# A change to a kernel

A Trainium2 kernel in raw Bass. Each change is traced through the code before it is run; then its result is given, and at the end why.

## The inputs

From the reference program:

~~~python
D_MODEL = 2048
BATCH = 1
SEQ = 256
DEPTH = 1
MEM_LEN = 256
A_HEADS = 6
A_HEAD_DIM = 128
A_KV_RANK = 256
IDX_HEADS = 16
IDX_DIM = 64
TOPK_MAX = 256
Q_BLOCK = 128
B_HEADS = 12
B_KV_HEADS = 2
B_HEAD_DIM = 64
WINDOW = 128
BAND_BLOCK = 128
C_HEADS = 4
C_HEAD_DIM = 128
NUM_BUCKETS = 32
MAX_DISTANCE = 128
EPS = 1e-6
A_WIDTH = A_HEADS * A_HEAD_DIM
B_WIDTH = B_HEADS * B_HEAD_DIM
B_KV_WIDTH = B_KV_HEADS * B_HEAD_DIM
C_WIDTH = C_HEADS * C_HEAD_DIM
N_BRANCH = 3
IN_SIZES = (A_WIDTH, A_KV_RANK, IDX_HEADS * IDX_DIM, IDX_DIM, IDX_HEADS, A_WIDTH,
            B_WIDTH, B_KV_WIDTH, B_KV_WIDTH, B_WIDTH,
            C_WIDTH, C_WIDTH,
            N_BRANCH * D_MODEL)
IN_COLS = sum(IN_SIZES)
N_META = 16
POOL_WIDTH = D_MODEL // 2
POOL_WINDOWS = (2, 4, 8, 16)
N_POOL_GROUPS = len(POOL_WINDOWS)
POOL_GROUP_DIM = POOL_WIDTH // N_POOL_GROUPS
CONV_WIDTH = D_MODEL // 2
CONV_KERNEL = 31
D_FF = 4 * D_MODEL
IN_COLS_2 = POOL_WIDTH + 2 * CONV_WIDTH + 2 * D_MODEL
def setup_inputs(seed=0):
    out = dict(first_inputs(seed))
    for name, value in second_inputs(seed + 1).items():
        if name != "x":
            out[name + "_2"] = value
    return out
def setup_inputs(seed=0):
    import zlib
    import numpy as np
    out = dict(_drawn_inputs(seed))
    spreads = {}
    factors = {'norm_g': 2.907,
     'kv_norm_g': 8.0,
     'idx_k_ln_g': 4.277,
     'idx_k_ln_b': 7.786,
     'q_norm_a': 8.0,
     'k_norm_a': 8.0,
     'q_norm_b': 8.0,
     'k_norm_b': 8.0,
     'sinks_b': 200.0,
     'mem_norm_g': 8.0,
     'q_norm_c': 8.0,
     'k_norm_c': 8.0,
     'gate_bias': 8.0,
     'b_dw_2': 200.0,
     'conv_ln_b_2': 200.0,
     'meta_2': 6.211,
     'g_pre_mix_2': 8.0,
     'pool_scale_2': 8.0,
     'conv_ln_g_2': 64.0,
     'g_post_mix_2': 8.0,
     'g_pre_mlp_2': 8.0,
     'g_post_mlp_2': 8.0}
    for name, (base, spread) in spreads.items():
        noise = np.random.default_rng([zlib.crc32(name.encode()), seed]).standard_normal(out[name].shape)
        drawn = base * np.exp(spread * noise) if base else spread * noise
        out[name] = __import__('jax').numpy.asarray(drawn.astype(out[name].dtype))
    for name, factor in factors.items():
        out[name] = (out[name] * factor).astype(out[name].dtype)
    return out
~~~

## The kernel

This version passes the check below. Parts that the changes do not touch are left out, as marked.

~~~python
import math
from contextlib import ExitStack
import numpy as np
import concourse.bass as bass
from concourse import mybir
F32 = mybir.dt.float32
F32R = mybir.dt.float32r
ALU = mybir.AluOpType
ACT = mybir.ActivationFunctionType
AX = mybir.AxisListType.X
P = 128
D = 2048
KT = D // P
T = 256
META = 16
TM = T + META
A_HEADS, B_HEADS, C_HEADS = 6, 12, 4
IDX_HEADS, IDX_DIM, B_DIM = 16, 64, 64
# ... lines 19 to 30 left out
ROW = 512
SLAB = 4
STAGES = 8
COPIES = 16
PAIRS = 4
# ... lines 36 to 75 left out
def repeat(eng, count, unroll, body, chain=None, links=0):
# ... lines 77 to 92 left out
    def __init__(self, w, col0, slabs, rhs, ready=None, width=None, cols=GROUP, stride=GROUP, row0=0, rows=None, fine=False):
        self.w, self.col0, self.slabs, self.rhs, self.width, self.cols, self.stride, self.row0 = w, col0, slabs, rhs, width, cols, stride, row0
        self.ready, self.rows, self.by_rows, self.fine = ready, rows, cols == ROW, fine
class Job:
    def __init__(self, steps, parts, unroll, by_tile=0, in_turns=False):
        self.steps, self.parts, self.unroll, self.by_tile = steps, parts, unroll, by_tile
# ... lines 99 to 102 left out
        self.S = len(self.pieces)
# ... lines 104 to 113 left out
def build(nc, A, out):
    ctx = ExitStack()
    with ctx:
# ... lines 117 to 125 left out
        stage_rows = at("stage_rows", 0, [P, STAGES, 2, ROW])
        high_rows = at("high_rows", 32, [P, PAIRS, 2, ROW], F32R)
        low_rows = at("low_rows", 48, [P, PAIRS, 2, ROW], F32R)
        params = at("params", 64, [P, PARAMS])
        ident = at("ident", 66, [P, P])
# ... lines 131 to 138 left out
        Z = 85
        hT = at("hT", Z, [P, KT, 2, T], F32R)
        late = at("late", Z + 32, [P, 26, T])
        mem_pair = at("mem_pair", Z + 32, [P, KT, 2, T], F32R)
        bkv = at("bkv", Z + 58, [P, 2, 2 * P])
        mem_in = at("mem_in", Z + 64, [P, 2, D])
# ... lines 145 to 204 left out
        aux = ctx.enter_context(nc.psum_tensor("aux", [P, 4, 512], F32))
# ... lines 206 to 222 left out
        landed = [sem(f"landed{s}") for s in range(STAGES)]
        issued, high_done, split_done, used, acc_free = sem("issued"), sem("high_done"), sem("split_done"), sem("used"), sem("acc_free")
        act_link, dve_link, pool_link = sem("act_link"), sem("dve_link"), sem("pool_link")
        S = {}
        def s(name):
            if name not in S:
                S[name] = sem(name)
            return S[name]
        starts = bucket_starts()
        A = {n: (v[0] if v.shape[0] == 1 else v) for n, v in A.items()}
        def column(name, k=0):
            return params[:, COL[name] + k:COL[name] + k + 1]
        RS = {"x": 0, "mem": 2, "ik": 4, "ck": 6, "aq": 14, "ckv": 26, "ak": 28, "cq": 40, "bq": 48, "bk": 72}
# ... lines 236 to 244 left out
        INDEX_AT = {"early": {21: 0, 22: 2, 25: 4, 26: 6, 29: 8, 30: 10}, "late": {0: 12, 1: 14}}
        TOPK_AT = {n: r for r, n in enumerate((3, 5, 6, 8, 9, 11, 12, 14))}
        HEADS = [("A", h) for h in range(A_HEADS)] + [("C", h) for h in range(C_HEADS)] + [("B", h) for h in range(B_HEADS)]
# ... lines 248 to 254 stand in the diff
        META_AT = 4
        UP_B, HEADS_END = 11, 44
        MERGED_AT = {"w_up_b": {UP_B * r + 12: r for r in range(3)}, "w_o": {1: 3}}
        RESIDUAL_AT = {"w_o": {8 * r + 9: r for r in range(3)}, "glu_in": {0: 3}}
        SQUARES_AT = {8: 0, 16: 1, 24: 2, 31: 3}
# ... lines 260 to 269 stand in the diff
            return table.get(n - lag)
        def head_cols(kind, t):
            if kind == "C":
                return t * T, (t + 1) * T
# ... lines 274 to 296 left out
        class Tokens:
            def __init__(self, pair, first):
                self.pair, self.first = pair, first
            def __getitem__(self, at):
                _, k, half, cols = at
                return self.pair[:, k, half, self.first + cols.start:self.first + cols.stop]
        def by_rows(w, col0, slabs, lhs, ready=None):
# ... lines 304 to 315 left out
        for w, b, slabs, before in (("w_up_a", 0, 3, 0), ("w_up_c", 2, 2, 3), ("w_up_b", 1, 3, 5)):
# ... lines 317 to 339 left out
        for name, job in order:
# ... lines 341 to 344 left out
        def load_slab(sp, job, i, u, idx):
            step = i * job.unroll + u
            n, n_static = job.slab(i, u, idx)
            p, _, k, kt, _ = job.pieces[idx]
            slot = n_static % STAGES
            sp.wait_ge(split_done, n + 1)
            sp.sem_inc(issued, 1)
            rows = slice((p.row0 + k) * P, (p.row0 + k + kt) * P)
            src = p.w[rows, bass.ds(p.col0 + step * p.stride, p.cols)] if p.stride else p.w[POOL_ORDER[step], :, :]
            sp.dma_start((stage_rows if p.by_rows else stage)[:, slot, 0:kt, 0:p.cols], src.rearrange("(k p) n -> p k n", p=P)).then_inc(landed[slot], 16)
        def round_high(act, job, i, u, idx):
# ... lines 356 to 358 left out
            act.wait_ge(landed[slot], 16 * (n_static // STAGES + 1) + i * (16 * (job.unroll * job.S // STAGES)))
            act.wait_ge(used, n + 1)
            src, high = (stage_rows, high_rows) if p.by_rows else (stage, w_high)
            act.activation(high[:, pr, 0:kt, 0:p.cols], src[:, slot, 0:kt, 0:p.cols], ACT.Copy).then_inc(high_done, 1)
        def subtract_low(dve, job, i, u, idx):
# ... lines 364 to 366 left out
            dve.wait_ge(high_done, n + 1)
            src, high, low = (stage_rows, high_rows, low_rows) if p.by_rows else (stage, w_high, w_low)
            dve.tensor_tensor(low[:, pr, 0:kt, 0:p.cols], src[:, slot, 0:kt, 0:p.cols],
                              high[:, pr, 0:kt, 0:p.cols].bitcast(F32), ALU.subtract).then_inc(split_done, 1)
        def stream(eng, split, name, body=None, chain=None, links=0, beside=None, lead=None, hold=0, at_once=False):
            job = jobs[name]
            tail = -(-PAIRS // job.S)
            def step(i, u, known):
                for idx, (_, part, _, _, last) in enumerate(job.pieces):
                    ahead = u * job.S + idx + PAIRS
# ... lines 377 to 383 left out
                    elif known:
                        n = job.slab0 + i * job.unroll * job.S + ahead
                        if n < len(stream_of_slabs):
                            j2, s2, idx2 = stream_of_slabs[n]
                            split(eng, j2, s2 // j2.unroll, s2 % j2.unroll, idx2)
                    else:
                        split(eng, job, i, ahead // job.S, ahead % job.S)
                    if last and body and not at_once:
                        body(i, u, part)
                    if beside:
                        beside((i * job.unroll + u) * job.S + idx)
            count = job.steps - tail
            looped = 0 if beside or count // job.unroll < 2 else count // job.unroll * job.unroll
            if looped:
                repeat(eng, looped, job.unroll, lambda i, u: step(i, u, False), chain, links * job.unroll)
            for n in range(looped, job.steps):
                step(n // job.unroll, n % job.unroll, True)
        def by_tile(pe, job, i, u):
            pieces = list(enumerate(job.pieces))[-job.by_tile:]
            for t in range(2):
                for idx, (p, part, k0, kt, _) in pieces:
                    n, n_static = job.slab(i, u, idx)
                    pr = n_static % PAIRS
                    _, bank, _ = job.group(i, u, part)
                    if t == 0:
                        if p.ready:
                            name, before = p.ready
                            pe.wait_ge(s(name), before + (k0 + kt + 1) // 2)
                        pe.wait_ge(split_done, STAGES + n + 1)
                    bk = acc[:, 2 * bank + t, 0:p.cols]
                    for k in range(kt):
                        final = k0 + k == sum(p.slabs) - 1
                        high, low = high_rows[:, pr, k, 0:p.cols], low_rows[:, pr, k, 0:p.cols]
                        x_high, x_low = (p.rows[:, k0 + k, half, t * P:(t + 1) * P] for half in range(2))
                        pe.matmul(bk, x_high, high, start=False, stop=False)
                        pe.matmul(bk, x_high, low, start=False, stop=False)
                        mm = pe.matmul(bk, x_low, high, start=False, stop=final)
                    if t == 1:
# ... lines 422 to 428 stand in the diff
                        by_tile(pe, job, i, u)
                    continue
                n, n_static = job.slab(i, u, idx)
                g, bank, _ = job.group(i, u, part)
                if k0 == 0:
# ... lines 434 to 444 stand in the diff
                        bk = acc[:, 2 * bank + t, 0:p.cols]
                        x_high, x_low = (p.rows[:, k0 + k, half, t * P:(t + 1) * P] for half in range(2))
                        pe.matmul(bk, x_high, high, start=first, stop=False)
                        pe.matmul(bk, x_high, low, start=False, stop=False)
                        mm = pe.matmul(bk, x_low, high, start=False, stop=final)
                for ks, j in [(range(a, min(a + (2 if halved else kt), kt)), j) for a in range(0, kt, 2 if halved else kt)
                              for j in range(0 if p.rows else p.cols // P)]:
                    bk = acc[:, 2 * bank + j, :]
                    if halved and j == 0:
                        name, before = p.ready
# ... lines 455 to 457 left out
                    if p.width:
                        for k in ks:
                            first, final = k0 + k == 0, last and k == kt - 1
                            a, b = p.rhs(k0 + k if p.stride else 2 * POOL_ORDER[u] + k)
                            dst = bk[:, 0:p.width]
                            pe.matmul(dst, tile(w_high, k), b, start=first, stop=False)
                            pe.matmul(dst, tile(w_low, k), a, start=False, stop=False)
                            mm = pe.matmul(dst, tile(w_high, k), a, start=False, stop=final)
# ... lines 466 to 471 left out
                    for k in ks[1 if opened else 0:]:
                        mm = pe.matmul(bk, tile(w_high, k), p.rhs(k0 + k)[0], start=False, stop=last and k == kt - 1, skip_group_check=True)
                mm.then_inc(used, 1)
                if beside:
                    beside((i * job.unroll + u) * job.S + idx)
        def group_done(eng, job, i, u, part=0):
# ... lines 478 to 486 left out
        def _(sp):
# ... lines 488 to 490 left out
            def load_rows(group, members, name_of_sem):
                at_row = 0
                for name, n in members:
                    sp.dma_start(prow[at_row:at_row + n, group, :], rows(name)).then_inc(s(name_of_sem), 16)
                    at_row += n
                return at_row
            def other_params():
                at_row = load_rows(1, ROWS1, "params_in")
                for name in HALF_ROWS:
                    for half in range(2):
                        sp.dma_start(prow[at_row:at_row + 1, 1, half * 64:half * 64 + 64], A[name].rearrange("(a n) -> a n", a=1)).then_inc(s("params_in"), 16)
                    at_row += 1
                taps = A["w_dw_2"].rearrange("t (c n) -> (t c) n", n=P)
                for half in range(2):
                    sp.dma_start(prow[0:DW_ROWS // 2, 2 + half, :], taps[half * DW_ROWS // 2:(half + 1) * DW_ROWS // 2, :]).then_inc(s("params_in"), 16)
                sp.dma_start(relb[:], A["rel_bias"]).then_inc(s("params_in"), 16)
                sp.dma_start(sinks, A["sinks_b"].partition_broadcast(P)).then_inc(s("sinks_in"), 16)
            x_of_rows = A["x"][0] if A["x"].shape[0] == 1 else A["x"]
            for name in names:
                job = jobs[name]
# ... lines 511 to 517 stand in the diff
                            for c in X_AFTER[n]:
                                cols = slice(c * 512, (c + 1) * 512)
                                sp.dma_start(x_in[:, :, cols], xr[:, cols].rearrange("(t p) d -> p t d", p=P)).then_inc(s("x_in"), 16)
                        if n == 9:
                            other_params()
                    continue
                repeat(sp, job.steps, job.unroll, lambda i, u: [load_slab(sp, job, i, u, idx) for idx in range(job.S)])
            for e in range(8):
                t, r = e // 4, e % 4
                sp.wait_ge(s("rows_ready"), e + 1)
                sp.dma_start(out[0, t * P:(t + 1) * P, r * ROW:(r + 1) * ROW], y_rows[:, t, r * ROW:(r + 1) * ROW]).then_inc(s("stored"), 16)
            sp.wait_ge(s("stored"), 16 * 8)
        @block.gpsimd
        def _(pool):
            link = Chain(pool, pool_link)
            link(pool.memset(ones[:], 1.0))
            pool.sem_inc(s("ones_made"), 1)
            link(pool.memset(ident[:], 0.0))
            link(pool.affine_select(out=ident[:], in_=ident[:], compare_op=ALU.not_equal, fill=1.0, base=0,
                                    pattern=[[-1, P]], channel_multiplier=1))
            pool.sem_inc(s("ident_made"), 1)
# ... lines 539 to 542 left out
            pool.sem_inc(s("consts"), 1)
# ... lines 544 to 550 left out
            for r in range(P // COPIES):
                first = r * COPIES
                pool.wait_ge(used, PAIRS + jobs["early"].slab0 + READ_AT + 2 * r)
                pool.dma_start(toep[first:first + COPIES, :, :],
                               bass.AP(bias_dram, P - 1 - first, [[3 * P - 1, COPIES], [3 * P * COPIES, NB], [1, T]])).then_inc(s("toep_in"), 16)
# ... lines 556 to 604 left out
            for q, g in enumerate(POOL_ORDER):
# ... lines 606 to 615 left out
                pool.sem_inc(s("windowed"), 1)
# ... lines 617 to 620 left out
            for e in range(6):
                r, t = e // 2, e % 2
                v = y_rows[:, t, r * ROW:(r + 1) * ROW]
                pool.wait_ge(s("row_squared"), e + 1)
                pool.tensor_tensor(v, v, gain_rows[:, r * ROW:(r + 1) * ROW], ALU.mult).then_inc(s("y_scaled"), 1)
        @block.scalar
        def _(act):
            def rounding(name, body=None, beside=None, at_once=False):
# ... lines 629 to 635 stand in the diff
                act.activation(r, r, ACT.Sqrt).then_inc(s("chain_root"), 1)
            def chain_root(c):
                a, b = CHAINS[c]
# ... lines 639 to 645 stand in the diff
            def row_squares(src, kind, t, done):
# ... lines 647 to 657 stand in the diff
                act.wait_ge(s("chain_done"), 2)
                act.wait_ge(acc_free, 2 + group)
                for t in range(2):
                    act.activation(dst[:, t, :], banks[:, t, :], ACT.Copy, scale=rs_col("mem", t)).then_inc(s("mem_rows"), 1)
# ... lines 662 to 668 stand in the diff
                    if n == 5:
                        act.wait_ge(s("x_in"), 64)
                    else:
                        act.wait_ge(s("input_squared"), 1)
                    row_squares(x_in, "x", n - 5, "input_squared")
                if n == 7:
                    chain_root(0)
                if n in (8, 9):
# ... lines 677 to 683 stand in the diff
                    act.wait_ge(s("params_copied"), 5)
                if 10 <= n < 14:
                    for q in (2 * (n - 10), 2 * (n - 10) + 1):
# ... lines 687 to 693 left out
            stream(act, round_high, "mem_kv", beside=beside_mem, lead=lead_mem)
# ... lines 695 to 725 left out
            def index_steps(name, n):
                first = stages(INDEX_AT[name], n, 0)
# ... lines 728 to 732 left out
            def head_steps(name, n):
                unit = stages(TURN_AT[name], n, 0)
                if unit is not None:
# ... lines 736 to 745 left out
                    act.activation(dst, turned_banks[:, 0:w], ACT.Copy).then_inc(s("probs_copied"), len(unit))
# ... lines 747 to 762 left out
            def turned_keys(dst, bank, gain, turned, count, done):
                act.wait_ge(s(turned), count)
                act.activation(dst, aux[:, bank, :].rearrange("p (a t) -> p a t", a=2), ACT.Copy, scale=gain).then_inc(s(done), 1)
            def beside_early(n):
# ... lines 767 to 777 left out
                if n == 17:
                    for a in range(2):
                        act.activation(ckv_pair[:, a, 0, :], early[:, E_CKV + a, :], ACT.Copy, scale=column("kv_norm_g", a)).then_inc(s("ckv_high"), 1)
# ... lines 781 to 783 left out
            def kv_body(i, u, part):
# ... lines 785 to 790 left out
                for t in range(2):
                    act.activation(kv_rows[:, t, r * ROW:(r + 1) * ROW], banks[:, t, :], ACT.Copy, scale=rs_col("ckv", t)).then_inc(s("kv_rows"), 1)
# ... lines 793 to 864 left out
            def high_scaled(pair, q, bank, first_col, gain, turned_sem, done):
                act.wait_ge(s(turned_sem), q + 1)
                for a in range(2):
                    k = 2 * q + a
                    act.activation(pair[:, k, 0, first_col:first_col + T], aux[:, bank, a * T:(a + 1) * T], ACT.Copy,
                                   scale=column(gain, k)).then_inc(s(done), 1)
# ... lines 871 to 888 left out
                head_steps("w_up_c", n)
            gate_groups("w_up_a", 0, 3, lambda n: head_steps("w_up_a", n))
            gate_groups("w_up_c", 4, 5, beside_up_c)
# ... lines 892 to 933 left out
            def layer_norm_steps(n):
# ... lines 935 to 944 left out
                if q is not None:
                    act.wait_ge(s("conv_scaled"), q + 1)
                    for k in (2 * q, 2 * q + 1):
                        act.activation(square[:, q % 2, (k % 2) * T:(k % 2 + 1) * T], conv[:, k, :], ACT.Sigmoid,
                                       bias=column("conv_ln_b_2", k), scale=column("conv_ln_g_2", k)).then_inc(s("conv_sig"), 1)
                        act.wait_ge(s("conv_sig"), k + 1)
                        act.activation(conv[:, k, :], conv[:, k, :], ACT.Identity,
                                       bias=column("conv_ln_b_2", k), scale=column("conv_ln_g_2", k)).then_inc(s("conv_affine"), 1)
            def conv_high(q):
# ... lines 954 to 956 left out
                act.activation(conv_pair[:, 2 * q:2 * q + 2, 0, :], conv[:, 2 * q:2 * q + 2, :], ACT.Copy).then_inc(s("conv_high"), 1)
            def sigmoid_rows(dst, banks, done, count):
                for t in range(2):
                    act.activation(dst[t], banks[:, t, :], ACT.Sigmoid, scale=rs_1[:, t:t + 1]).then_inc(s(done), 1)
                act.wait_ge(s(done), count)
                act.sem_inc(acc_free, 1)
            def gate_b_body(i, u, part):
                r = 4 * i + u
                banks, group = group_done(act, jobs["conv_gates"], i, u, part)
                if part == 1:
                    for a in range(2):
                        k = 2 * POOL_ORDER[r] + a
                        act.activation(y_pair[:, k, 0, :], banks[:, a, 0:T], ACT.Copy, scale=column("pool_scale_2", k)).then_inc(s("y_high"), 1)
# ... lines 970 to 991 left out
            def mixed_squares(banks, r, t):
# ... lines 993 to 995 left out
                act.activation(square[:, t, 0:ROW], banks[:, t, :], ACT.Square, accum_out=sums_2[:, t, r:r + 1]).then_inc(s("mix_squared"), 1)
# ... lines 997 to 1019 left out
            stream(act, round_high, "w_o_2", mixed_body, beside=beside_wo_2, lead=last_mixed)
# ... lines 1021 to 1025 left out
            def square_residual(n):
                if n < 8:
# ... lines 1028 to 1030 left out
                    act.activation(square[:, t, 0:ROW], h_rows[:, t, r * ROW:(r + 1) * ROW], ACT.Square,
                                   accum_out=sums_3[:, t, r:r + 1]).then_inc(s("h2_squared"), 1)
            def last_down(i, u, part):
                r = 2 * i + u
                for t in range(2):
# ... lines 1036 to 1039 left out
                    act.activation(square[:, e % 2, 0:ROW], y_rows[:, t, r * ROW:(r + 1) * ROW], ACT.Square,
                                   accum_out=row_sums[:, t, r:r + 1]).then_inc(s("row_squared"), 1)
                    if r == 3:
                        act.wait_ge(s("chain_var"), 11 + t)
                        act.activation(out_rs[:, t:t + 1], out_rs[:, t:t + 1], ACT.Sqrt).then_inc(s("chain_root"), 1)
            for q in range(4):
                rounding(f"w_up{q}", beside=square_residual if q == 0 else None)
# ... lines 1047 to 1057 stand in the diff
                for _ in range(count):
                    pe.transpose(aux[:, bank, P:2 * P], ident[:], ident[:])
            pe.sem_inc(used, PAIRS)
            pe.wait_ge(s("ident_made"), 1)
            keep_running(5, 2)
            pe.wait_ge(s("consts"), 1)
            pe.wait_ge(s("params0_in"), 16 * len(ROWS0))
            pe.transpose(aux[:, 3, 0:N0], prow[0:N0, 0, :], ident[0:N0, 0:N0]).then_inc(s("params_turned"), 1)
            def turn_unit(src, q, first):
                if q >= 4:
                    pe.wait_ge(s("pair_ready"), first + q - 3)
                for a in range(2):
                    k = 2 * q + a
# ... lines 1071 to 1082 stand in the diff
                        pe.wait_ge(s(f"mem_in{q // 2}"), 16)
                    turn_unit(mem_in, q, 0)
                if n == 9:
                    pe.wait_ge(s("pair_ready"), 8)
                    pe.wait_ge(s("params_in"), 16 * (len(ROWS1) + 2 * len(HALF_ROWS) + 3))
                    for q, (c0, w) in enumerate(PARAM_GROUPS[1:]):
                        pe.transpose(aux[:, 3, q * P:q * P + w], prow[0:w, 1 + q, :], ident[0:w, 0:w])
                    pe.transpose(aux[0:NB, 3, 3 * P:3 * P + BUCKETS], relb[:], ident[0:BUCKETS, 0:BUCKETS]).then_inc(s("params_turned"), 1)
                if 10 <= n < 14:
                    if n == 10:
                        pe.wait_ge(s("x_scaled"), 2)
                    for q in (2 * (n - 10), 2 * (n - 10) + 1):
# ... lines 1095 to 1101 stand in the diff
                    head_sums(i)
            def head_sums(i):
                kind, r = SQUARED[i]
# ... lines 1105 to 1110 left out
                for t in range(2):
                    for a in range(1 if kind == "ik" else 2):
                        v = square[:, i % 2, a * T + t * P:a * T + (t + 1) * P]
                        if kind == "ik":
                            mm = pe.matmul(aux[:, 1, base + t:base + t + 1], v[0:IDX_DIM, :], ones[0:IDX_DIM, 0:1], start=True, stop=True)
                        elif kind == "ckv":
                            mm = pe.matmul(aux[:, 1, base + t:base + t + 1], v, ones[:, 0:1], start=(a == 0), stop=(a == 1))
                        elif kind == "bq":
                            c = base + t * B_HEADS + 2 * (2 * r + a)
                            mm = pe.matmul(aux[:, 1, c:c + 2], v, halves[:], start=True, stop=True)
                        else:
                            c = base + t * (A_HEADS if kind == "aq" else C_HEADS) + 2 * r + a
                            mm = pe.matmul(aux[:, 1, c:c + 1], v, ones[:, 0:1], start=True, stop=True)
                mm.then_inc(s("summed"), 1)
            def turn_keys(rows, bank, p, done):
                for a in range(2):
                    h = 2 * p + a
                    for t in range(2):
                        mm = pe.transpose(aux[:, bank, (2 * a + t) * P:(2 * a + t + 1) * P], rows[:, t, h * P:(h + 1) * P], ident[:])
                mm.then_inc(s(done), 1)
            def index_steps(name, n):
                first = stages(INDEX_AT[name], n, 0)
                for h in () if first is None else (first, first + 1):
# ... lines 1134 to 1141 left out
            def beside_early(n):
                if n == 1:
# ... lines 1144 to 1146 left out
                    for t in range(2):
                        mm = pe.transpose(aux[:, 2, t * P:(t + 1) * P], ikw[:, t * P:(t + 1) * P], ident[:])
                    mm.then_inc(s("iw_turned"), 1)
                sum_steps("early", n)
                if n == 6:
                    pe.wait_ge(s("ik_diag"), 2)
                    for t in range(2):
                        mm = pe.matmul(aux[:, 1, t * P:(t + 1) * P], ones[:], k_diag[:, t, :], start=True, stop=True)
                    mm.then_inc(s("ik_spread"), 1)
# ... lines 1156 to 1163 left out
            def unit_logits(unit):
# ... lines 1165 to 1171 left out
                for h in unit:
# ... lines 1173 to 1184 left out
                    for t in range(2):
                        lo, hi = head_cols(kind, t)
                        mm = pe.matmul(aux[:, logits_bank(h), lo:hi], q[:, t * P:(t + 1) * P], k[:, 0:hi - lo], start=True, stop=True)
                    mm.then_inc(s("qk"), 1)
            def turn_probs(unit):
# ... lines 1190 to 1195 left out
                for h in unit:
                    l, w = logits_of(h)
                    for c in range(w // P):
                        mm = pe.transpose(turned_banks[:, at:at + P], l[:, c * P:(c + 1) * P], ident[:])
                        at += P
                mm.then_inc(s("probs_turned"), len(unit))
            def weigh_values(unit):
# ... lines 1203 to 1205 left out
                for h in unit:
# ... lines 1207 to 1217 left out
                    if kind == "C":
                        for t in range(2):
                            for st in range(2):
                                at = (2 * t + st) * P
                                mm = pe.matmul(dst[:, t * P:(t + 1) * P], v[:, st, lo:hi], p[:, at:at + P], start=(st == 0), stop=(st == 1))
                    else:
                        pe.matmul(dst[:, 0:P], v[:, 0, lo:hi], p[:, 0:P], start=True, stop=True)
                        pe.matmul(dst[:, P:T], v[:, 0, lo:hi], p[:, P:2 * P], start=True, stop=False)
                        mm = pe.matmul(dst[:, P:T], v[:, 1, lo:hi], p[:, 2 * P:3 * P], start=False, stop=True)
# ... lines 1227 to 1232 left out
            def beside_late(name):
                def steps(n):
# ... lines 1235 to 1245 left out
                    if n == 55:
                        pe.wait_ge(s("bk_scaled"), 1)
                        for t in range(2):
                            mm = pe.transpose(aux[:, 1, t * P:(t + 1) * P], bkv[:, t, 0:P], ident[:])
# ... lines 1250 to 1257 left out
            products("w_up_c", lambda n: head_steps("w_up_c", n))
            def turn_rows(rows, q, bank, done):
                for a in range(2):
                    k = 2 * q + a
                    for t in range(2):
                        mm = pe.transpose(aux[:, bank, (2 * a + t) * P:(2 * a + t + 1) * P], rows[:, t, k * P:(k + 1) * P], ident[:])
# ... lines 1264 to 1275 left out
            def residual_turn(name, n):
# ... lines 1277 to 1280 left out
                for q in (2 * r, 2 * r + 1):
                    if q >= 2:
                        pe.wait_ge(s("pair_ready"), 16 + q - 1)
                    turn_rows(h_rows, q, 2 + q % 2, "h1_turned")
            def beside_wo(n):
                merged_turn("w_o", n)
                if n == META_AT:
                    pe.wait_ge(s("meta_in"), 16)
                    pe.wait_ge(s("merged_ready"), 8)
                    for k in range(KT):
                        mm = pe.transpose(aux[:, 0, k * META:(k + 1) * META], meta_in[:, k * P:(k + 1) * P], ident[0:META, 0:META])
                    mm.then_inc(s("meta_turned"), 1)
                residual_turn("w_o", n)
            def beside_values(n):
                residual_turn("glu_in", n)
                if n == 2:
                    pe.wait_ge(s("diag"), 3)
                    pe.matmul(aux[:, 1, 0:META], ones[0:META, :], meta_diag[:], start=True, stop=True)
                    for t in range(2):
                        mm = pe.matmul(aux[:, 1, META + t * P:META + (t + 1) * P], ones[:], diag[:, t, :], start=True, stop=True)
                    mm.then_inc(s("rstd_spread"), 1)
# ... lines 1302 to 1326 left out
            def turn_tile(q, t):
                for a in range(2):
                    k = 2 * q + a
                    mm = pe.transpose(aux[:, q % 4, (2 * a + t) * P:(2 * a + t + 1) * P], h_rows[:, t, k * P:(k + 1) * P], ident[:])
                return mm
            def turn_h2(r):
                pe.wait_ge(s("h2_rows"), 2 * r + 2)
                for q in (2 * r, 2 * r + 1):
                    pe.wait_ge(s("pair_ready"), 24 + q - 3)
# ... lines 1336 to 1348 left out
        def _(dve):
            link = Chain(dve, dve_link)
            dve.sem_inc(split_done, STAGES)
            dve.sem_inc(acc_free, 2)
            dve.wait_ge(s("params_turned"), 1)
            dve.tensor_copy(params[:, 0:N0], aux[:, 3, 0:N0]).then_inc(s("params_copied"), 1)
            dve.wait_ge(s("params_copied"), 1)
            def other_params():
                dve.wait_ge(s("params_turned"), 2)
                for q, (c0, n) in enumerate(PARAM_GROUPS[1:]):
                    dve.tensor_copy(params[:, c0:c0 + n], aux[:, 3, q * P:q * P + n]).then_inc(s("params_copied"), 1)
                dve.tensor_copy(relT[:], aux[0:NB, 3, 3 * P:3 * P + BUCKETS]).then_inc(s("params_copied"), 1)
                dve.wait_ge(s("params_copied"), 5)
            def bias_rows(eighth):
                dve.wait_ge(s("consts"), 1)
                for b in range(eighth * BUCKETS // 8, (eighth + 1) * BUCKETS // 8):
                    lo = T - starts[b + 1]
                    hi = T - starts[b]
                    mm = dve.tensor_scalar(brow[:, lo:hi], zrow[:, lo:hi], relT[:, b:b + 1], None, ALU.add)
                if eighth < 7:
                    return
                mm.then_inc(s("bias_rows"), 1)
# ... lines 1371 to 1374 left out
            def chain_var(c, *parts):
                for kind, first, src, inv_d, eps in parts:
                    n = src.shape[-1]
                    link.put(dve.tensor_scalar(rs[:, RS[kind] + first:RS[kind] + first + n], src, inv_d, eps, ALU.mult, ALU.add))
                dve.wait_ge(dve_link, link.n)
                dve.sem_inc(s("chain_var"), 1)
            def chain_inverse(c):
# ... lines 1382 to 1384 left out
                dve.sem_inc(s("chain_done"), 1)
            def own(kind, n):
                return sq[:, RS[kind]:RS[kind] + n]
# ... lines 1388 to 1403 stand in the diff
            def fold_into(name, dst, tile0=0, done=None):
                job = jobs[name]
                def body(i, u, part):
                    banks, group = group_done(dve, job, i, u)
                    g = i * job.unroll + u
                    dve.wait_ge(acc_free, 2 + group)
# ... lines 1410 to 1416 stand in the diff
                    dve.wait_ge(s("input_squared"), 2)
                    chain_var(0, ("x", 0, own("x", 2), 1.0 / D, EPS))
                    chain_inverse(0)
                    for t in range(2):
                        dve.tensor_scalar(x_in[:, t, :], x_in[:, t, :], rs_col("x", t), None, ALU.mult).then_inc(s("x_scaled"), 1)
                if n == 9:
                    other_params()
                    for i, (a, b) in enumerate((("q_norm_a", "k_norm_a"), ("q_norm_c", "k_norm_c"), ("q_norm_b", "k_norm_b"))):
                        link(dve.tensor_tensor(k_gain[:, i:i + 1], column(a), column(b), ALU.mult))
                if n == 12:
                    for half in range(2):
                        dve.tensor_scalar(center[:, half * 64:half * 64 + 64], ident[0:64, 0:64], 1.0 / IDX_DIM, None, ALU.subtract).then_inc(s("center"), 1)
# ... lines 1429 to 1431 left out
                if n == 12:
                    dve.wait_ge(s("input_squared"), 4)
                    chain_var(1, ("mem", 0, own("mem", 2), 1.0 / D, EPS))
                if n == 13:
                    chain_inverse(1)
            stream(dve, subtract_low, "mem_kv", None, link, 0, beside_mem, lead_mem)
# ... lines 1438 to 1445 left out
            def index_steps(name, n):
                first = stages(INDEX_AT[name], n, 0)
                if first == 0:
                    link(dve.memset(score[:], 0.0))
                for h in () if first is None else (first, first + 1):
# ... lines 1451 to 1457 left out
                if first == IDX_HEADS - 2:
                    dve.wait_ge(s("idx_added"), 2 * IDX_HEADS)
                    dve.sem_inc(s("scored"), 1)
# ... lines 1461 to 1473 left out
            def head_logits(h):
# ... lines 1475 to 1477 left out
                products = aux[:, logits_bank(h), :]
# ... lines 1479 to 1507 left out
                dve.sem_inc(s("logits"), 1)
# ... lines 1509 to 1639 left out
                dve.sem_inc(s("pair_ready"), 1)
# ... lines 1641 to 1674 left out
                head_steps("w_up_c", n)
# ... lines 1676 to 2031 left out
~~~

## The check

Each version is built for the chip and then run in the instruction-level simulator with its race detector on. The run must end, and the outputs must be finite and agree with the reference within bounds. A version can fail by a data race, a semaphore race, a deadlock, NaN or inf, wrong values, a read of memory that it has not written, or a refusal by the build. The simulator fills memory that was never written with NaN and refuses most reads of bytes that still belong to an earlier tile.

## Change 1, to the kernel above

~~~diff
--- before.py
+++ after.py
@@ -248,7 +248,7 @@
         UNITS = [(h,) for h in range(A_HEADS + C_HEADS)] + [(h, h + 1) for h in range(A_HEADS + C_HEADS, len(HEADS), 2)]
         PLACES = {"late": (0, [(17 + 4 * i, 21 + 4 * i, 25 + 4 * i) for i in range(6)]),
                   "w_up_a": (6, [(1, 5, 9), (5, 9, 13), (9, 13, 18), (13, 20, 23), (20, 25, 28), (25, 31, 34), (31, 36, 39)]),
-                  "w_up_c": (13, [(3, 10, 13), (10, 14, 17), (14, 20, 23)])}
+                  "w_up_c": (13, [(3, 10, 13), (10, 15, 18), (15, 21, 24)])}
         def unit_table(stage):
             return {name: {at[stage]: UNITS[first + i] for i, at in enumerate(places)} for name, (first, places) in PLACES.items()}
         LOGITS_AT, TURN_AT, VALUES_AT = unit_table(0), unit_table(1), unit_table(2)
@@ -260,10 +260,10 @@
         MIXED_AT = {"conv_out": {4 * r + 5: r for r in range(3)}, "w_o_2": {1: 3}}
         SILU_AT = {48: 0, 50: 1, 53: 2}
         LATE = {"late": 0, "bkv": 24, "late2": 28}
-        MEM_AFTER = {1: [(4, 256, 512)], 2: [(1, 512, 1024)], 3: [(2, 1024, 1536)], 5: [(3, 1536, 2048)]}
+        MEM_AFTER = {0: [(4, 256, 512)], 2: [(1, 512, 1024)], 3: [(2, 1024, 1536)], 5: [(3, 1536, 2048)]}
         X_AFTER = {5: (0,), 6: (1,), 7: (2, 3)}
-        def mem_units(n):
-            return (n + 2,) if n < 6 else ()
+        def mem_units(n, ahead):
+            return (n + ahead,) if n + ahead < 8 else ()
         def rs_col(kind, i=0):
             return rs[:, RS[kind] + i:RS[kind] + i + 1]
         def stages(table, n, lag):
@@ -422,7 +422,7 @@
                         mm.then_inc(used, 1)
                 if t == 0:
                     mm.then_inc(s("tile0_done"), 1)
-        def multiply(pe, job, i, u, beside=None):
+        def multiply(pe, job, i, u, beside=None, first_slab=None):
             for idx, (p, part, k0, kt, last) in enumerate(job.pieces):
                 if job.by_tile and i * job.unroll + u == job.steps - 1 and idx >= job.S - job.by_tile:
                     if idx == job.S - job.by_tile:
@@ -434,11 +434,15 @@
                     pe.wait_ge(acc_free, g + 1)
                 pr = n_static % PAIRS
                 halved = p.fine and (i, u, idx) == (0, 0, 0)
-                if p.ready and not halved:
+                by_k = first_slab if idx == 0 else None
+                if p.ready and not halved and not by_k:
                     name, before = p.ready
                     pe.wait_ge(s(name), before + ((0 if p.stride else 2 * u) + k0 + kt + 1) // 2)
-                pe.wait_ge(split_done, STAGES + n + 1)
+                if not by_k:
+                    pe.wait_ge(split_done, STAGES + n + 1)
                 for k in range(kt if p.rows else 0):
+                    if by_k:
+                        by_k(k)
                     first, final = k0 + k == 0, last and k == kt - 1
                     high, low = (v[:, pr, k, 0:p.cols] for v in ((high_rows, low_rows) if p.by_rows else (w_high, w_low)))
                     for t in range(2):
@@ -511,7 +515,12 @@
                 if name == "mem_kv":
                     xr = x_of_rows
                     for n in range(2 * job.S):
-                        load_slab(sp, job, 0, n // job.S, n % job.S)
+                        if n == 0:
+                            for k in range(2):
+                                sp.dma_start(stage_rows[:, 0, k, :], A["w_mem_kv"][k * P:(k + 1) * P, 0:ROW]).then_inc(s("first_in") if k == 0 else landed[0], 16)
+                            sp.sem_inc(issued, 1)
+                        else:
+                            load_slab(sp, job, 0, n // job.S, n % job.S)
                         for c, lo, hi in MEM_AFTER.get(n, ()):
                             sp.dma_start(mem_in[:, :, lo:hi], A["mem"][:, lo:hi].rearrange("(t p) d -> p t d", p=P)).then_inc(s(f"mem_in{c}"), 16)
                         if n in X_AFTER:
@@ -629,7 +638,8 @@
                 stream(act, round_high, name, body, beside=beside, at_once=at_once)
             head_count = [0]
             act.dma_start(prow[0:N0, 0, :], A["mem_norm_g"].rearrange("(a n) -> a n", n=P)).then_inc(s("params0_in"), 16)
-            act.dma_start(mem_in[:, :, 0:256], A["mem"][:, 0:256].rearrange("(t p) d -> p t d", p=P)).then_inc(s("mem_in0"), 16)
+            act.dma_start(mem_in[:, :, 0:P], A["mem"][:, 0:P].rearrange("(t p) d -> p t d", p=P)).then_inc(s("mem_in0"), 16)
+            act.dma_start(mem_in[:, :, P:2 * P], A["mem"][:, P:2 * P].rearrange("(t p) d -> p t d", p=P)).then_inc(s("mem_in5"), 16)
             def root():
                 r = rstd[:, 0:T]
                 act.wait_ge(s("chain_var"), 8)
@@ -639,7 +649,7 @@
                 act.wait_ge(s("chain_var"), c + 1)
                 act.activation(rs[:, a:b], rs[:, a:b], ACT.Sqrt).then_inc(s("chain_root"), 1)
             def high_unit(pair, gain, q, first):
-                act.wait_ge(s("turned_pe"), first + q + 1)
+                act.wait_ge(s("turned_pe"), first + q + 2)
                 for a in range(2):
                     k = 2 * q + a
                     act.activation(pair[:, k, 0, :], aux[:, q % 4, a * T:(a + 1) * T], ACT.Copy, scale=column(gain, k)).then_inc(s("pair_high"), 1)
@@ -647,11 +657,18 @@
                 act.activation(junk[:], src[:, t, :], ACT.Square, accum_out=sq[:, RS[kind] + t:RS[kind] + t + 1]).then_inc(s(done), 1)
             act.wait_ge(s("ones_made"), 1)
             act.activation(rs[:, 0:1], ones[:, 0:1], ACT.Sqrt)
-            for q in range(4):
+            act.wait_ge(s("first_in"), 16)
+            act.activation(high_rows[:, 0, 0, :], stage_rows[:, 0, 0, :], ACT.Copy).then_inc(s("pair_high"), 1)
+            act.wait_ge(s("params_copied"), 1)
+            act.wait_ge(s("turned_pe"), 1)
+            act.activation(mem_pair[:, 0, 0, :], aux[:, 0, 0:T], ACT.Copy, scale=column("mem_norm_g", 0)).then_inc(s("pair_high"), 1)
+            act.wait_ge(landed[0], 16)
+            act.activation(high_rows[:, 0, 1, :], stage_rows[:, 0, 1, :], ACT.Copy).then_inc(high_done, 1)
+            act.wait_ge(s("turned_pe"), 2)
+            act.activation(mem_pair[:, 1, 0, :], aux[:, 0, T:2 * T], ACT.Copy, scale=column("mem_norm_g", 1)).then_inc(s("pair_high"), 1)
+            for q in range(1, 4):
                 round_high(act, jobs["mem_kv"], 0, 0, q)
-                if q == 0:
-                    act.wait_ge(s("params_copied"), 1)
-                if q < 2:
+                if q < 3:
                     high_unit(mem_pair, "mem_norm_g", q, 0)
             def mem_evacuate(step, dst):
                 banks, group = group_done(act, jobs["mem_kv"], 0, step)
@@ -662,7 +679,7 @@
                 act.wait_ge(s("mem_rows"), 2 * step + 2)
                 act.sem_inc(acc_free, 1)
             def lead_mem(n):
-                for q in mem_units(n):
+                for q in mem_units(n, 3):
                     high_unit(mem_pair, "mem_norm_g", q, 0)
             def beside_mem(n):
                 if n in (5, 6):
@@ -677,7 +694,7 @@
                     act.wait_ge(s("input_squared"), 2)
                     if n == 9:
                         act.wait_ge(s("input_squared"), 3)
-                    for c in range(5):
+                    for c in range(6):
                         act.wait_ge(s(f"mem_in{c}"), 16)
                     row_squares(mem_in, "mem", n - 8, "input_squared")
                 if n == 10:
@@ -1047,11 +1064,11 @@
                 rounding(f"w_down{q}", last_down if q == 3 else None)
         @block.tensor
         def _(pe):
-            def products(name, beside=None):
+            def products(name, beside=None, first=None):
                 job = jobs[name]
                 if beside:
                     for step in range(job.steps):
-                        multiply(pe, job, step // job.unroll, step % job.unroll, beside)
+                        multiply(pe, job, step // job.unroll, step % job.unroll, beside, None if step else first)
                     return
                 repeat(pe, job.steps, job.unroll, lambda i, u: multiply(pe, job, i, u))
             def keep_running(count, bank):
@@ -1071,12 +1088,23 @@
                     for t in range(2):
                         mm = pe.transpose(aux[:, q % 4, (2 * a + t) * P:(2 * a + t + 1) * P], src[:, t, k * P:(k + 1) * P], ident[:])
                 mm.then_inc(s("turned_pe"), 1)
-            for q in range(2):
-                keep_running(6 if q else 11, 2)
-                pe.wait_ge(s(f"mem_in{4 * q}"), 16)
-                turn_unit(mem_in, q, 0)
+            keep_running(5, 2)
+            for k in range(2):
+                pe.wait_ge(s("mem_in5" if k else "mem_in0"), 16)
+                for t in range(2):
+                    mm = pe.transpose(aux[:, 0, (2 * k + t) * P:(2 * k + t + 1) * P], mem_in[:, t, k * P:(k + 1) * P], ident[:])
+                mm.then_inc(s("turned_pe"), 1)
+            keep_running(8, 2)
+            def first_products(k):
+                if k == 0:
+                    pe.wait_ge(s("first_unit"), 2)
+                    return
+                pe.wait_ge(s("mem_in4"), 16)
+                turn_unit(mem_in, 1, 0)
+                pe.wait_ge(split_done, STAGES + 1)
+                pe.wait_ge(s("pair_ready"), 1)
             def beside_mem(n):
-                for q in mem_units(n):
+                for q in mem_units(n, 2):
                     if q == 3:
                         pe.wait_ge(s("params_copied"), 1)
                     if q % 2 == 0:
@@ -1095,7 +1123,7 @@
                         if q == 3:
                             pe.wait_ge(s("params_copied"), 5)
                         turn_unit(x_in, q, 8)
-            products("mem_kv", beside_mem)
+            products("mem_kv", beside_mem, first_products)
             products("ikw")
             def sum_steps(name, n):
                 for i in SUM_AT[name].get(n, ()):
@@ -1388,16 +1416,25 @@
             def sums(kind, n):
                 return aux[:, 1, SUMS[kind]:SUMS[kind] + n]
             def low_unit(pair, gain, q, first):
-                dve.wait_ge(s("pair_high"), 2 * (first + q) + 2)
+                dve.wait_ge(s("pair_high"), 2 * (first + q) + 3)
                 for a in range(2):
                     k = 2 * q + a
                     link.put(dve.scalar_tensor_tensor(out=pair[:, k, 1, :], in0=aux[:, q % 4, a * T:(a + 1) * T], scalar=column(gain, k),
                                                       in1=pair[:, k, 0, :].bitcast(F32), op0=ALU.mult, op1=ALU.subtract))
                 dve.wait_ge(dve_link, link.n)
                 dve.sem_inc(s("pair_ready"), 1)
-            for q in range(4):
+            for k in range(2):
+                if k == 0:
+                    dve.wait_ge(s("pair_high"), 1)
+                else:
+                    dve.wait_ge(high_done, 1)
+                dve.tensor_tensor(low_rows[:, 0, k, :], stage_rows[:, 0, k, :], high_rows[:, 0, k, :].bitcast(F32), ALU.subtract).then_inc(s("first_unit") if k == 0 else split_done, 1)
+                dve.wait_ge(s("pair_high"), k + 2)
+                dve.scalar_tensor_tensor(out=mem_pair[:, k, 1, :], in0=aux[:, 0, k * T:(k + 1) * T], scalar=column("mem_norm_g", k),
+                                         in1=mem_pair[:, k, 0, :].bitcast(F32), op0=ALU.mult, op1=ALU.subtract).then_inc(s("first_unit") if k == 0 else s("pair_ready"), 1)
+            for q in range(1, 4):
                 subtract_low(dve, jobs["mem_kv"], 0, 0, q)
-                if q < 2:
+                if q < 3:
                     low_unit(mem_pair, "mem_norm_g", q, 0)
             def splitting(name, body, links=0, beside=None, at_once=False):
                 stream(dve, subtract_low, name, body, link, links, beside, at_once=at_once)
@@ -1410,7 +1447,7 @@
                     fold(dve, dst[:, bass.ds(tile0 + g * 2, 2), :], banks).then_inc(acc_free, 1)
                 return body
             def lead_mem(n):
-                for q in mem_units(n):
+                for q in mem_units(n, 3):
                     low_unit(mem_pair, "mem_norm_g", q, 0)
             def beside_mem(n):
                 if n == 7:
~~~

### Trace

1. Hunks in order.
   - `PLACES["w_up_c"]`: the last two units move one slab later.
   - `MEM_AFTER`: memory columns 256:512 are issued after slab 0. `mem_units` gains `ahead`.
   - `multiply`: gains `first_slab`, which for slab 0 replaces the `ready` and `split_done` waits by a call per k.
   - SP: slab 0 of `mem_kv` becomes two DMAs, on `first_in` and `landed[0]`.
   - ACT: `mem_in` 0:256 splits over `mem_in0` and `mem_in5`. Slab 0 and unit 0 are handled per k. Waits on `turned_pe` shift by one. The square loop waits on six `mem_in` semaphores.
   - PE: unit 0 is transposed per k into `aux` bank 0, unit 1 inside `first_products`.
   - DVE: slab 0 and unit 0 go per k with `first_unit`. Waits on `pair_high` shift by one.

2. Does moving `w_up_c` to 24 run past its job? A by-rows step holds 16 k-tiles of gate in 8 slabs plus 2 for `w_up_c`, so 10 slabs by 4 steps gives n = 0..39. That agrees with `UP_B = 11` and `HEADS_END = 44` for a 3-slab sibling. Index 24 is reached. Units 13, 14 and 15 keep the pattern in which the next logits share the previous turn, at n = 10 and n = 15. All engines read one table. Other work beside these slabs is left out.

3. SP slab 0. The k = 0 DMA fills `stage_rows[:, 0, 0, :]` and raises `first_in` to 16. The k = 1 DMA fills half 1 and raises `landed[0]` to 16. Slab 8 would raise `landed[0]` to 32, and it is issued only after `split_done` reaches 9. That increment is on the DVE k = 1 subtraction, which is behind the k = 0 subtraction in a strict FIFO and after ACT's `landed[0]` wait through `high_done`. The dropped `split_done >= 1` wait guarded a slot that nothing had used. `issued` still gets one increment.

4. Counts of `turned_pe`. Unit 0 gives 1 and 2, unit 1 gives 3, unit 7 gives 9. `first + q + 2` asks 3 for q = 1, 9 for q = 7, and 10 for x unit 0 (first = 8). All match.

5. Counts of `pair_high`. The k = 0 weight rounding gives 1, `mem_pair` k = 0 gives 2, k = 1 gives 3, and unit 1 gives 4 and 5. `2 * (first + q) + 3` asks 5 for unit 1 and 19 for x unit 0: 3 + 14 + 2 = 19. `pair_ready` still gains one per unit.

6. Are the operands of slab 0 ready on PE? For k = 0, `first_unit >= 2` follows the low row and low half. DVE had waited `pair_high` 1 and 2, which cover both ACT high copies. For k = 1, `split_done >= STAGES + 1` covers high and low rows through `high_done`, and `pair_ready >= 1` covers `mem_pair` k = 1 through `pair_high` 3. Each increment comes from one engine, and no other increment can stand in. The accumulator wait `acc_free` remains.

7. Can the new look-ahead lock up? ACT unit 1 needs `turned_pe` 3, which PE posts inside k = 1 before its own waits on slab 0. ACT unit 2 needs 4, which `beside_mem(0)` posts after slab 0. ACT's `lead_mem(n)` wants unit n + 3, turned at PE's `beside_mem(n + 1)`. That follows slab n + 1, which needs `pair_ready` n + 2. DVE has posted n + 3 by then, and slabs to n + 3 are split. For n = 4, unit 7 follows slab 5, while slabs 0..7 are split. The last unit is 7 on every engine: PE n = 5, ACT and DVE n = 4. Where exactly `lead` is called is left out, but a call on either side of the split leaves these margins. No cycle appears.

8. Memory columns: PE k = 0 reads 0:128 after `mem_in0`, k = 1 reads 128:256 after `mem_in5`, unit 1 reads 256:512 after `mem_in4`. Row squares wait for indices 0 to 5, which cover all 2048 columns. No unwritten byte is read.

9. Does anything order users of `aux` bank 0? PE runs, for k = 0, two transposes into `aux[:, 0, 0:256]`, then `mm.then_inc(s("turned_pe"), 1)`. For k = 1 it waits only on `mem_in5` and writes `aux[:, 0, 256:512]`. ACT, after `turned_pe >= 1`, reads `aux[:, 0, 0:T]`. The bank is 512 fp32, 2 KiB, so both halves are one bank, on all four quadrants. PE's k = 1 transposes wait for no `pair_high` or other ACT increment, and ACT's k = 0 copy does not wait for `turned_pe` 2. The accesses are unordered.

10. Is disjointness of columns enough? The Trainium skill's PSUM page says a TensorE write and a ScalarE access to one bank and quadrant at once raise `PSUM_COLLISION`, even at disjoint columns, and asks for guarding by bank. So disjoint bytes do not close this. The removed form did: `turn_unit` wrote all four blocks of bank 0 and posted once, so a reader began after the last write.

11. A second pair of the same kind: DVE reads `aux[:, 0, 0:T]` after `pair_high` 2, while ACT goes on to read `aux[:, 0, T:2 * T]` after `turned_pe` 2 and `landed[0]`. ACT does not wait for DVE. The same page counts read against read as a collision. The old `low_unit` waited for both ACT halves. Reuse by unit 4 is ordered: PE waits `pair_ready >= 1`.

12. Operand rules: `scalar_tensor_tensor` has one PSUM tensor input, one SBUF tensor, and a pointer scalar. All start at partition 0. ACT reads PSUM and writes SBUF. Both are legal. `keep_running` writes bank 2 only, before unit 2 on the same engine.

13. Weighing: semaphore counts, data arrival and progress close. The unclosed place is bank 0, where PE's second pair of transposes and ACT's first copy have no order, followed by ACT against DVE. A check by bytes alone would let the version through, since the columns are disjoint. A check by bank would report it at the start of the kernel, before any value is wrong. The forecast is a PSUM bank conflict.

Verdict before the run: it fails with a data race (chance of passing: 39 in 100).

### Result

The version failed with a data race.

~~~text
PsumBankConflict: PSUM bank conflict (core 0): PE WRITE(aux) and the earlier Activation READ(aux) both use PSUM bank 4, partitions 0-31, and nothing orders them: the earlier instruction is Activation instruction #6 and engine PE is only synchronized with Activation instructions through #0.
Prior Instruction I-3005 : ACT Activation wait:S[turned_pe]>=1 out=[dt.float32r@mem_pair_67_set:[[8192, 128], [1, 256]]] in=[dt.float32@aux_set:[[2048, 128], [1, 256]], 0, dt.float32@params_55_set:[[354, 128], [1, 1]], 0] func=ActivationFunctionType.Copy  update:S[pair_high]++1
Current Instruction I-5873 :  PE Matmult wait:S[mem_in5]>=16 out=[dt.float32@aux_set+256:[[2048, 128], [1, 128]]] in=[dt.float32@ident_56_set:[[128, 128], [1, 128]], dt.float32@mem_in_69_set+128:[[4096, 128], [1, 128]]] start_tensor_calc=True stop_tensor_calc=True is_transpose=True tile_size=(128, 128) tile_position=(0, 0) 
~~~

## Trying a fix

Step 9 found it: Activation I-3005, released by `turned_pe` at 1, reads `aux` bank 0 (PSUM bank 4), while PE's I-5873 at `aux_set+256` waits only for `mem_in5`. Step 11's ACT and DVE pair shares the slip. A second bank for k = 1 cures both.

~~~diff
--- before.py
+++ after.py
@@ -666,5 +666,5 @@
             act.activation(high_rows[:, 0, 1, :], stage_rows[:, 0, 1, :], ACT.Copy).then_inc(high_done, 1)
             act.wait_ge(s("turned_pe"), 2)
-            act.activation(mem_pair[:, 1, 0, :], aux[:, 0, T:2 * T], ACT.Copy, scale=column("mem_norm_g", 1)).then_inc(s("pair_high"), 1)
+            act.activation(mem_pair[:, 1, 0, :], aux[:, 2, 0:T], ACT.Copy, scale=column("mem_norm_g", 1)).then_inc(s("pair_high"), 1)
             for q in range(1, 4):
                 round_high(act, jobs["mem_kv"], 0, 0, q)
@@ -1093,7 +1093,7 @@
                 pe.wait_ge(s("mem_in5" if k else "mem_in0"), 16)
                 for t in range(2):
-                    mm = pe.transpose(aux[:, 0, (2 * k + t) * P:(2 * k + t + 1) * P], mem_in[:, t, k * P:(k + 1) * P], ident[:])
+                    mm = pe.transpose(aux[:, 2 * k, t * P:(t + 1) * P], mem_in[:, t, k * P:(k + 1) * P], ident[:])
                 mm.then_inc(s("turned_pe"), 1)
-            keep_running(8, 2)
+            keep_running(8, 1)
             def first_products(k):
                 if k == 0:
@@ -1431,5 +1431,5 @@
                 dve.tensor_tensor(low_rows[:, 0, k, :], stage_rows[:, 0, k, :], high_rows[:, 0, k, :].bitcast(F32), ALU.subtract).then_inc(s("first_unit") if k == 0 else split_done, 1)
                 dve.wait_ge(s("pair_high"), k + 2)
-                dve.scalar_tensor_tensor(out=mem_pair[:, k, 1, :], in0=aux[:, 0, k * T:(k + 1) * T], scalar=column("mem_norm_g", k),
+                dve.scalar_tensor_tensor(out=mem_pair[:, k, 1, :], in0=aux[:, 2 * k, 0:T], scalar=column("mem_norm_g", k),
                                          in1=mem_pair[:, k, 0, :].bitcast(F32), op0=ALU.mult, op1=ALU.subtract).then_inc(s("first_unit") if k == 0 else s("pair_ready"), 1)
             for q in range(1, 4):
~~~

The k = 1 half moves to bank 2, so each bank has one writer, then ACT, then DVE, each behind a semaphore. `keep_running(8, 1)` leaves bank 2 alone and precedes unit 1 on PE. Unit 2 reuses bank 2 after slab 0, which waits for `pair_ready` 1. Counts stay the same. A hidden fault in the moved `w_up_c` places remains possible, since much beside them is left out; passing is likelier. Chance of passing: 77 in 100.

The patched version passed the check.

The run bears out that the bank 0 conflict is gone and that no second fault stops the check; the patched version was not run on a chip. The patch cures the fault: k = 0 uses bank 0 and k = 1 bank 2, and no wait is added, so the per-k handling stays whole. It also parts step 11's pair, which no message reported. The edits and the moved `w_up_c` places were not tested alone.

## Why change 1 failed

The deciding rule, from the skill's PSUM page and applied by the checker, is order per bank × quadrant, not per column. Before the change, `turn_unit` wrote all four blocks of the bank and posted once, so ACT came after the last write, and DVE waited for both ACT copies.

By that page a chip would be harmed whenever the accesses overlap: `PSUM_COLLISION`, status 1004, and mostly wrong data for the reader. Whether they would overlap on a chip was not tried.

The trace in hindsight. Step 9 decided it and step 10 named the right rule. Recounted and holding: `turned_pe` 3, 9 and 10, `pair_high` 5 and 19, `split_done` 9.

Step 1 is loose on `PLACES["w_up_c"]`: the logits of unit 14 stay at index 10, and only its turn and its values move. Step 7 is loose in one clause: `first_products(0)` waits for `first_unit` 2, a wait on slab 0, before PE posts `turned_pe` 3. No cycle follows, since ACT and DVE reach that count without unit 1.

The result settles the doubt in step 13: the checker orders by bank, not by bytes. Step 11's second pair is real in the code. The trace missed a third: DVE's k = 0 read of bank 0 waits for `pair_high` 2, which does not cover PE's k = 1 transposes, and these wait for no reader. It was not reported either, and the second bank removes it. The pass agrees with steps 2 to 8 on counts and progress, in the simulator. Step 2 rested on left-out job lines, and step 7 on the left-out place of the `lead` call.

To carry over. When one semaphore post per PSUM bank is split into posts per half, check that each later write to the bank is ordered, one way or the other, with the readers of the earlier half in the same 32-partition quadrant, and that readers there on two engines are ordered too, even where the columns are disjoint. Giving the halves separate banks removes the need between the two halves; later writes to each bank, and readers of one half on two engines, must still be ordered.
